# A change to a kernel

A Trainium2 kernel in raw Bass. Each change is traced through the code before it is run; then its result is given, and at the end why.

## The inputs

From the reference program:

~~~python
D_MODEL = 2048
BATCH = 1
SEQ = 256
DEPTH = 1
PLE_DIM = 256
D_FF = 5632
EPS = 1e-6
MLA_HEADS = 8
QK_NOPE = 128
QK_ROPE = 64
QK_HEAD = QK_NOPE + QK_ROPE
V_HEAD = 128
Q_LORA = 512
KV_LORA = 256
ROPE_BASE = 10000.0
Q_BLOCK = 128
MLA_OUT = MLA_HEADS * V_HEAD
MLA_IN = Q_LORA + KV_LORA + QK_ROPE
RWKV_HEAD = 64
RWKV_HEADS = 16
RWKV_DIM = RWKV_HEADS * RWKV_HEAD
DECAY_LORA = 64
AAA_LORA = 64
GATE_LORA = 128
GN_EPS = 64e-5
RWKV_IN = 3 * RWKV_DIM + DECAY_LORA + AAA_LORA + GATE_LORA
D_MIX = MLA_OUT + RWKV_DIM
D_IN = MLA_IN + RWKV_IN
kernel_name = "hymba_mla_rwkv7_macaron_ple"
~~~

The reference program's inputs, by name, type and shape:

~~~text
x: float32 [1, 256, 2048]
p: float32 [1, 1, 256, 256]
norm_ffn1: float32 [1, 2048]
w1_gate: float32 [1, 2048, 5632]
w1_up: float32 [1, 2048, 5632]
w1_down: float32 [1, 5632, 2048]
norm_mix: float32 [1, 2048]
w_in: float32 [1, 2048, 4160]
q_a_norm: float32 [1, 512]
w_q_b: float32 [1, 512, 1536]
kv_a_norm: float32 [1, 256]
w_kv_b: float32 [1, 256, 2048]
q_norm: float32 [1, 192]
k_norm: float32 [1, 192]
mu_shift: float32 [1, 3328]
w0: float32 [1, 1024]
w_w2: float32 [1, 64, 1024]
a0: float32 [1, 1024]
w_a2: float32 [1, 64, 1024]
w_g2: float32 [1, 128, 1024]
k_k: float32 [1, 1024]
k_a: float32 [1, 1024]
r_k: float32 [1, 16, 64]
ln_x_w: float32 [1, 1024]
ln_x_b: float32 [1, 1024]
w_out: float32 [1, 2048, 2048]
norm_ffn2: float32 [1, 2048]
w2_gate: float32 [1, 2048, 5632]
w2_up: float32 [1, 2048, 5632]
w2_down: float32 [1, 5632, 2048]
norm_ple: float32 [1, 2048]
w_ple_gate: float32 [1, 2048, 2048]
w_ple_proj: float32 [1, 256, 2048]
~~~

## The kernel

This version passes the check below. Parts that the changes do not touch are left out, as marked.

~~~python
from collections import namedtuple
from contextlib import ExitStack
import numpy as np
import concourse.bass as bass
from concourse import mybir
F32 = mybir.dt.float32
F32R = mybir.dt.float32r
U32 = mybir.dt.uint32
ALU = mybir.AluOpType
ACT = mybir.ActivationFunctionType
X_AXIS = mybir.AxisListType.X
P = 128
SEQ, D, FF, PLE = 256, 2048, 5632, 256
TT = SEQ // P
KD = D // P
HEADS, NOPE, ROPE, VH = 8, 128, 64, 128
QK = NOPE + ROPE
HALF = ROPE // 2
Q_LORA, KV_LORA = 512, 256
MLA_IN = Q_LORA + KV_LORA + ROPE
RH, RN = 16, 64
RD = RH * RN
LORA = 64 + 64 + 128
# ... lines 24 to 28 left out
COLS = 512
BLK = 2048
NFF = FF // COLS
FKT = COLS // P
# ... lines 33 to 35 left out
WIN = FFN1 + FFN_BLOCKS
WIN_CHUNKS = [(0, Q_LORA), (Q_LORA, KV_LORA + ROPE), (MLA_IN + 3 * RD, LORA)] + \
             [(MLA_IN + COLS * j, COLS) for j in (0, 2, 4, 1, 3, 5)]
NEARLY = 3
QB = WIN + 4 * NEARLY
KVB = QB + HEADS * QK // COLS
WIN2 = KVB + 2
LATE = 4 * (len(WIN_CHUNKS) - NEARLY)
WOUT = WIN2 + LATE
PROJ = WOUT + 16
# ... lines 46 to 90 left out
def hybrid_layer(nc, table, w, out):
    where = constant_table()[1]
    ctx = ExitStack()
    with ctx:
# ... lines 95 to 116 left out
        hT_hi = sb("hT_hi", [P, FKT, SEQ], F32R)
        hT_lo = sb("hT_lo", [P, FKT, SEQ], F32R)
        con = sb("con", [P, table.shape[1]])
        gains = sb("gains", [P, 70])
# ... lines 121 to 154 left out
        zl = sb("zl", [P, TT, LORA], at=KR0)
# ... lines 156 to 159 left out
        qrT = sb("qrT", [P, 4, SEQ])
        krT = sb("krT", [P, 4, SEQ])
        rt = sb("rt", [P, 4, TT, HEADS, HALF], at=T0)
        kvT_hi = sb("kvT_hi", [P, 2, SEQ], F32R, at=T0 + 12288)
        kvT_lo = sb("kvT_lo", [P, 2, SEQ], F32R, at=T0 + 14336)
# ... lines 165 to 190 left out
        S = sb("S", [P, 2, RN])
# ... lines 192 to 220 left out
        PS = ctx.enter_context(nc.psum_tensor("PS", [P, 8, COLS], F32))
# ... lines 222 to 229 left out
        hi_ready, lo_ready, block_used = map(sem, ("hi_ready", "lo_ready", "block_used"))
        gains_turned, banks_read = sem("gains_turned"), sem("banks_read")
        xT_turned, xT_hi_ready, xT_ready = map(sem, ("xT_turned", "xT_hi_ready", "xT_ready"))
# ... lines 233 to 240 left out
        lora_mixed, lora_curved, lora_turned, lora_ready = map(sem, ("lora_mixed", "lora_curved", "lora_turned", "lora_ready"))
        lat_squares, lat_turned, lat_hi, lat_ready = map(sem, ("lat_squares", "lat_turned", "lat_hi", "lat_ready"))
# ... lines 243 to 266 left out
        def f32(t):
            return t.bitcast(F32)
        READ_FFN1, READ_OUT, READ_FFN2 = 2, 2 + 4 * NFF, 6 + 4 * NFF
        def load_block(sp, n, src, it=0):
            kt, c = src.shape[1], src.shape[2]
            if n >= RAW:
                sp.wait_ge(lo_ready, n - RAW + 1 + 12 * it)
            sp.dma_start(raw[:, n % RAW, 0:kt * c].rearrange("p (k c) -> p k c", k=kt), src).then_inc(
                raw_loaded[n % RAW], 16)
        def split_hi(act, n, it=0):
# ... lines 277 to 280 left out
            if n >= WHI:
                act.wait_ge(block_used, n - WHI + 1 + 12 * it)
            nc.scalar.activation(whi[:, n % WHI, 0:wd], raw[:, n % RAW, 0:wd], ACT.Copy).then_inc(hi_ready, 1)
        def split_lo(dve, n, it=0):
            if n >= BLOCKS:
                return
            wd = block_width(n)
            dve.wait_ge(hi_ready, n + 1 + 12 * it)
            if n >= WLO:
                dve.wait_ge(block_used, n - WLO + 1 + 12 * it)
            nc.vector.tensor_tensor(wlo[:, n % WLO, 0:wd], raw[:, n % RAW, 0:wd], f32(whi[:, n % WHI, 0:wd]),
                                    ALU.subtract).then_inc(lo_ready, 1)
        def products(pe, n, hi, lo, kts, banks, cols, first, last, it=0):
            pe.wait_ge(lo_ready, n + 1 + 12 * it)
            wd = cols * len(banks)
            for j, kt in enumerate(kts):
                for t in range(TT):
                    for g in range(len(banks)):
                        acc = PS[:, banks[g][t], 0:cols]
                        c = slice(j * wd + g * cols, j * wd + (g + 1) * cols)
                        st, en = first and j == 0, last and j == len(kts) - 1
                        a, b = hi[:, kt, t * P:(t + 1) * P], lo[:, kt, t * P:(t + 1) * P]
                        nc.tensor.matmul(acc, a, whi[:, n % WHI, c], start=st, stop=False)
                        nc.tensor.matmul(acc, a, wlo[:, n % WLO, c], start=False, stop=False)
# ... lines 305 to 318 stand in the diff
                        ins = nc.tensor.transpose(PS[:, turn_bank(k, u), j * SEQ + t * P:j * SEQ + (t + 1) * P],
                                                  x[:, t, (2 * u + j) * P:(2 * u + j + 1) * P], ident)
                ins.then_inc(xT_turned, 1)
        def xT_parts_hi(act, k, units):
            for u in units:
                act.wait_ge(xT_turned, 8 * k + u + 1)
                for j in range(2):
                    kt = 2 * u + j
                    ins = nc.scalar.activation(xT_hi[:, kt, :], PS[:, turn_bank(k, u), j * SEQ:(j + 1) * SEQ], ACT.Copy,
                                               scale=gains[:, 16 * k + kt:16 * k + kt + 1])
                ins.then_inc(xT_hi_ready, 1)
        def xT_parts_lo(dve, k, units):
            for u in units:
                dve.wait_ge(xT_hi_ready, 8 * k + u + 1)
                for j in range(2):
                    kt = 2 * u + j
                    ins = nc.vector.scalar_tensor_tensor(xT_lo[:, kt, :], PS[:, turn_bank(k, u), j * SEQ:(j + 1) * SEQ],
                                                         gains[:, 16 * k + kt:16 * k + kt + 1],
                                                         f32(xT_hi[:, kt, :]), ALU.mult, ALU.subtract)
                ins.then_inc(xT_ready, 1)
# ... lines 339 to 343 left out
        def h_turn(pe, f, i, it=0, b=6):
            pe.wait_ge(h_ready, NFF * f + i + 1 + it)
            if b == 6:
                pe.wait_ge(banks_read, (READ_FFN1, READ_FFN2)[f] + 4 * i + 4 * it)
# ... lines 348 to 352 left out
        def down(pe, f, n, i, it=0, last=False, turn_next=False):
            h_hi, h_lo = (last_hT_hi, last_hT_lo) if last else (hT_hi, hT_lo)
            for j in range(4):
# ... lines 356 to 359 left out
                if j >= 2 or last:
                    pe.wait_ge(banks_read, (READ_FFN1, READ_FFN2)[f] + 4 * i + j - 1 + 4 * it)
                products(pe, n + j, h_hi, h_lo, range(FKT), [(4 + 2 * (j % 2), 5 + 2 * (j % 2))], COLS, True, True, it)
                if last and j >= 2:
                    turn_x(pe, 2 * f + 1, (2 * j - 4, 2 * j - 3))
        def first_products(pe):
# ... lines 366 to 373 left out
            ins.then_inc(block_used, 1)
        def pe_columns(pe, f, n, i, it=0, turn_next=False):
            pe.wait_ge(silu_ready, NFF * f + i + 1 + it)
            for s in range(4):
                products(pe, n + s, xT_hi, xT_lo, range(4 * s, 4 * s + 4), [(0, 1)], COLS, s == 0, s == 3, it)
            h_turn(pe, f, i, it)
            for s in range(4):
# ... lines 381 to 387 stand in the diff
                    first_products(pe)
                else:
                    products(pe, B + s, xT_hi, xT_lo, range(4 * s, 4 * s + 4), [(0, 1)], COLS, s == 0, s == 3)
                if s < 2:
                    turn_x(pe, 2 * f, (2 * s + 4, 2 * s + 5))
            if f == 0:
                pe.wait_ge(banks_read, 1)
                pe.wait_ge(xT_ready, 6)
# ... lines 396 to 403 left out
        def silu(act, f, B, it=0):
            act.wait_ge(block_used, B + 4 + 12 * it)
            for t in range(TT):
                ins = nc.scalar.activation(silu_g[:, t, :], PS[:, t, :], ACT.Silu, scale=rstd[:, 4 * f + t:4 * f + t + 1])
            ins.then_inc(silu_ready, 1)
        def hT_part_hi(act, f, i, it=0, dst=None, b=6):
            act.wait_ge(h_turned, NFF * f + i + 1 + it)
            nc.scalar.activation((dst or hT_hi)[:, :, :].rearrange("p (b j) s -> p b (j s)", b=2), PS[:, b:b + 2, :],
                                 ACT.Copy).then_inc(hT_hi_ready, 1)
        def act_start(act):
            nc.scalar.activation(gate_step[:, 2:3], gains[:, 0:1], ACT.Copy).then_inc(table_loaded, 1)
            xT_parts_hi(act, 0, (0, 1))
            act.wait_ge(raw_loaded[0], 16)
            for c, done in ((slice(0, BLK // 2), first_hi_ready), (slice(BLK // 2, BLK), hi_ready)):
                nc.scalar.activation(whi[:, 0, c], raw[:, 0, c], ACT.Copy).then_inc(done, 1)
            for s in range(1, 4):
                xT_parts_hi(act, 0, (2 * s, 2 * s + 1))
                split_hi(act, s)
        def act_ffn(act, f, B):
# ... lines 423 to 429 stand in the diff
                if f and s < 2:
                    xT_parts_hi(act, 2 * f, (2 * s + 4, 2 * s + 5))
                if s == 2:
# ... lines 433 to 443 left out
            for s in range(12):
# ... lines 445 to 448 left out
                if s == 9:
                    hT_part_hi(act, f, NFF - 1, dst=last_hT_hi, b=0)
# ... lines 451 to 453 left out
        def hidden(dve, f, n, i, it=0):
            dve.wait_ge(silu_ready, NFF * f + i + 1 + it)
            dve.wait_ge(block_used, n + 12 * it)
# ... lines 457 to 460 left out
        def hT_part_lo(dve, f, i, it=0, dst=None, hi=None, b=6):
            dve.wait_ge(hT_hi_ready, NFF * f + i + 1 + it)
            nc.vector.tensor_tensor((dst or hT_lo)[:, :, :].rearrange("p (b j) s -> p b (j s)", b=2), PS[:, b:b + 2, :],
                                    f32((hi or hT_hi)[:, :, :]).rearrange("p (b j) s -> p b (j s)", b=2),
                                    ALU.subtract).then_inc(hT_ready, 1)
        def update_x(dve, n, j, factor, it=0):
            dve.wait_ge(block_used, n + 1 + 12 * it)
            b = 4 + 2 * (j % 2)
            for t in range(TT):
                ins = nc.vector.scalar_tensor_tensor(x[:, t, j * COLS:(j + 1) * COLS], PS[:, b + t, :], factor,
                                                     x[:, t, j * COLS:(j + 1) * COLS], ALU.mult, ALU.add)
            ins.then_inc(banks_read, 1)
        def dve_start(dve):
            xT_parts_lo(dve, 0, (0, 1))
            for c, begun, done in ((slice(0, BLK // 2), first_hi_ready, first_lo_ready), (slice(BLK // 2, BLK), hi_ready, lo_ready)):
                dve.wait_ge(begun, 1)
                nc.vector.tensor_tensor(wlo[:, 0, c], raw[:, 0, c], f32(whi[:, 0, c]), ALU.subtract).then_inc(done, 1)
            for s in range(1, 4):
                xT_parts_lo(dve, 0, (2 * s, 2 * s + 1))
                split_lo(dve, s)
        def dve_columns(dve, f, n, i, it=0):
            for s in range(12):
                if s:
                    split_lo(dve, n + s + 1, it)
# ... lines 485 to 488 left out
                if s >= 9:
                    update_x(dve, n + s - 1, s - 9, 0.5, it)
        def dve_ffn(dve, f, B):
# ... lines 492 to 498 stand in the diff
                if f and s < 2:
                    xT_parts_lo(dve, 2 * f, (2 * s + 4, 2 * s + 5))
                if s == 3:
                    dve.wait_ge(squares, 4 * f + 2)
                    factor(dve, 4 * f, 2, D)
                if (f, s) == (0, 6):
                    dve.wait_ge(gains_turned, 2)
                    nc.vector.tensor_copy(gains[:, 16:70], PS[:, 7, 16:70]).then_inc(banks_read, 1)
            split_lo(dve, B + 9)
            hidden(dve, f, B + 8, 0)
            with dve.Fori(0, NFF - 2) as it:
                dve_columns(dve, f, B + 8, 0, it)
                update_x(dve, B + 19, 3, 0.5, it)
                split_lo(dve, B + 8 + 12 + 1, it)
            n = B + FFN_BLOCKS - 16
            dve_columns(dve, f, n, NFF - 2)
            hT_part_lo(dve, f, NFF - 1, dst=last_hT_lo, hi=last_hT_hi, b=0)
            update_x(dve, n + 11, 3, 0.5)
            split_lo(dve, n + 13)
# ... lines 518 to 530 left out
        def pe_w_in(pe):
            turn_x(pe, 1, (4, 5))
            for ci, (_, cols) in enumerate(WIN_CHUNKS[:NEARLY]):
                if ci >= 2:
                    pe.wait_ge(z_evac, ci - 1)
                for s in range(4):
                    if ci == 0:
                        if s == 1:
                            turn_x(pe, 1, (6, 7))
                        pe.wait_ge(xT_ready, 8 + 2 * s + 2)
                    products(pe, WIN + 4 * ci + s, xT_hi, xT_lo, range(4 * s, 4 * s + 4), [CHUNK_BANKS[ci % 2]],
                             cols, s == 0, s == 3)
                    if (ci, s) == (2, 1):
                        pe.wait_ge(z_evac, 2)
                        for kt in range(6):
                            for t in range(TT):
                                ins = nc.tensor.transpose(
                                    PS[:, kt // 2, (kt % 2) * SEQ + t * P:(kt % 2) * SEQ + (t + 1) * P],
                                    zm[:, t, kt * P:(kt + 1) * P], ident)
                        ins.then_inc(lat_turned, 1)
            pe.wait_ge(lat_ready, 1)
# ... lines 552 to 557 stand in the diff
            for b in range(LATE):
                ci, s = NEARLY + b // 4, b % 4
                if b == 0:
                    pe.wait_ge(kv_evac, 1)
                elif s == 0:
# ... lines 563 to 569 stand in the diff
                    pe.wait_ge(z_evac, 4)
                    pe_turn_q(pe, 0)
                if b == 6:
                    pe_turn_k(pe, 0)
# ... lines 574 to 600 left out
        def pe_turn_lora(pe):
            pe.wait_ge(lora_curved, 2)
            for k, (a, n) in enumerate(((0, 64), (64, 64), (128, 128))):
                for t in range(TT):
                    ins = nc.tensor.transpose(PS[0:n, 2 + k // 2, (k % 2) * SEQ + t * P:(k % 2) * SEQ + (t + 1) * P],
                                              zl[:, t, a:a + n], ident)
            ins.then_inc(lora_turned, 1)
        def z_out(act, ci):
            act.wait_ge(block_used, win_block(ci) + 4)
# ... lines 610 to 612 left out
            for t in range(TT):
                dst = zm[:, t, 0:cols] if ci == 0 else zm[:, t, Q_LORA:MLA_IN] if ci == 1 else zl[:, t, :] if ci == 2 \
                    else zst[:, t, :]
                ins = nc.scalar.activation(dst, PS[:, z_banks(ci)[t], 0:cols], ACT.Copy, scale=rstd[:, 2 + t:3 + t])
# ... lines 617 to 623 stand in the diff
                if s == 2:
                    square_x(act, 1)
                if s == 4:
                    act.wait_ge(rstd_ready, 2)
# ... lines 628 to 639 stand in the diff
                            act.wait_ge(z_evac, 2)
                            nc.scalar.activation(PS[:, 3, 0:b - a], zm[:, t, a:b], ACT.Square,
                                                 accum_out=sums[:, 8 + 2 * k + t:9 + 2 * k + t]).then_inc(lat_squares, 1)
                            act.wait_ge(lat_squares, 2 * t + k + 1)
            split_hi(act, QB + 2)
            z_out(act, 2)
            act.wait_ge(rstd_ready, 4)
            for j in range(3):
                act.wait_ge(block_used, QB + j + 1)
                for t in range(TT):
                    ins = nc.scalar.activation(q[:, t, j * COLS:(j + 1) * COLS], PS[:, CHUNK_BANKS[(NEARLY + j) % 2][t], :],
# ... lines 651 to 660 stand in the diff
                    for t in range(TT):
                        c = (2 * half + g) * COLS
                        ins = nc.scalar.activation(kv[:, t, c:c + COLS], PS[:, 4 * half + 2 * g + t, :], ACT.Copy,
                                                   scale=rstd[:, 10 + t:11 + t])
                ins.then_inc(kv_evac, 1)
                split_hi(act, WIN2 + half + 1)
# ... lines 667 to 672 stand in the diff
                    act_squares(act, q4, 0, b - 2, QK, q_squares)
                if b in (4, 8, 12, 16):
                    z_out(act, NEARLY + b // 4 - 1)
# ... lines 676 to 709 left out
        def factor(dve, col, n, per_dim):
            nc.vector.tensor_scalar(rstd[:, col:col + n], sums[:, col:col + n], 1.0 / per_dim, EPS, ALU.mult, ALU.add).then_inc(
# ... lines 712 to 714 left out
        def rope(dve, v, heads):
# ... lines 716 to 719 left out
            for k, (a, tab) in enumerate(((v1, "cos"), (v2, "sin"), (v2, "cos"), (v1, "sin"))):
                link(dve, nc.vector.tensor_tensor(r[k], a, table_(tab), ALU.mult))
            link(dve, nc.vector.tensor_tensor(v1, r[0], r[1], ALU.subtract))
# ... lines 723 to 728 stand in the diff
                    xT_parts_lo(dve, 1, (6, 7))
                if s == 3:
                    dve.wait_ge(squares, 4)
# ... lines 732 to 751 stand in the diff
                    link(dve, nc.vector.tensor_tensor(pl[:, :, :], pl[:, :, :], mul[:, :].unsqueeze(1).broadcast_to([P, TT, LORA]), ALU.mult))
                    nc.vector.tensor_tensor(zl[:, :, :], zl[:, :, :], pl[:, :, :], ALU.add).then_inc(lora_mixed, 1)
            for b in range(LATE):
# ... lines 755 to 769 stand in the diff
                if b == 4:
                    dve_q(dve)
                if b == 6:
                    dve.wait_ge(qk_rstd, 2)
                    link(dve, nc.vector.tensor_scalar(ssq[:, 0, :, :], ssq[:, 0, :, :], float(QK) ** -0.5, None, ALU.mult))
# ... lines 775 to 857 left out
        def act_q_out(act, it):
            act.wait_ge(qk_turned, 2 * it + 1)
            nc.scalar.activation(qT[:, :, :].rearrange("p (b j) s -> p b (j s)", b=2), PS[:, 0:2, :], ACT.Copy).then_inc(qT_ready, 1)
            nc.scalar.activation(qrT[0:ROPE, :, :].rearrange("p (b j) s -> p b (j s)", b=2), PS[0:ROPE, 2:4, :], ACT.Copy).then_inc(qT_ready, 1)
        def act_k_out(act, it):
            act.wait_ge(qk_turned, 2 * it + 2)
            nc.scalar.activation(kT[:, :, :].rearrange("p (b j) s -> p b (j s)", b=2), PS[:, 0:2, :], ACT.Copy).then_inc(kT_ready, 1)
            nc.scalar.activation(krT[0:ROPE, :, :].rearrange("p (b j) s -> p b (j s)", b=2), PS[0:ROPE, 2:4, :], ACT.Copy).then_inc(kT_ready, 1)
        def act_exps(act, it):
            for i, sc in enumerate((sc0, sc1)):
                act.wait_ge(neg_max, 2 * it + i + 1)
                for hh in range(4):
                    ins = nc.scalar.activation(sc[:, hh, :], sc[:, hh, :], ACT.Exp, bias=mx[:, i, hh:hh + 1],
                                               scale=ssq[:, 0, i, 4 * it + hh:4 * it + hh + 1], accum_out=den[:, i, hh:hh + 1])
                ins.then_inc(exps, 1)
        def act_probs(act, it):
            for k in range(3):
                act.wait_ge(probs_turned, 3 * it + (k + 1 if k < 2 else 3))
                nc.scalar.activation(PT[k][:, :, :], PS[:, k, :].rearrange("p (h s) -> p h s", h=4), ACT.Copy).then_inc(PT_ready, 1)
        def act_heads(act, it):
            act.wait_ge(attended, it + 1)
            nc.scalar.activation(ho[:, 4 * it:4 * it + 4, :], PS[:, 0:2, :].rearrange("p b (j s) -> p (b j) s", j=2),
                                 ACT.Copy).then_inc(ho_ready, 1)
        def act_heads_hi(act):
            act.wait_ge(block_used, WOUT)
            act.wait_ge(ho_ready, 2)
            for it in range(2):
                nc.scalar.activation(xT_hi[:, 4 * it:4 * it + 4, :], ho[:, 4 * it:4 * it + 4, :], ACT.Copy).then_inc(head_hi, 1)
        def dve_heads_lo(dve, it):
            dve.wait_ge(head_hi, it + 1)
            nc.vector.tensor_tensor(xT_lo[:, 4 * it:4 * it + 4, :], ho[:, 4 * it:4 * it + 4, :],
                                    f32(xT_hi[:, 4 * it:4 * it + 4, :]), ALU.subtract).then_inc(heads_out, 1)
        def dve_k(dve):
# ... lines 891 to 896 left out
            nc.vector.tensor_scalar(ssq[:, 1, :, :], ssq[:, 1, :, :], 1.0 / QK, EPS, ALU.mult, ALU.add).then_inc(qk_var, 1)
# ... lines 898 to 900 left out
            nc.vector.tensor_tensor(kn4, kn4, gqk[:, 1, 0:NOPE].unsqueeze(1).unsqueeze(1).broadcast_to([P, TT, HEADS, NOPE]),
                                    ALU.mult).then_inc(k_gained, 1)
        def dve_q(dve):
            dve.wait_ge(q_squares, 2 * HEADS)
            nc.vector.tensor_scalar(ssq[:, 0, :, :], ssq[:, 0, :, :], 1.0 / QK, EPS, ALU.mult, ALU.add).then_inc(qk_var, 1)
# ... lines 906 to 908 left out
        def dve_mask(dve, it):
            rq = ssq[:, 0, :, 4 * it:4 * it + 4]
            for i, (sc, n) in enumerate(((sc0, P), (sc1, SEQ))):
# ... lines 912 to 916 left out
                nc.vector.scalar_tensor_tensor(mx[:, i, :], mx[:, i, :], -1.0, rq[:, i, :], ALU.mult, ALU.mult).then_inc(neg_max, 1)
        def dve_probs(dve, it):
            for i, (sc, n) in enumerate(((sc0, P), (sc1, SEQ))):
                dve.wait_ge(exps, 2 * it + i + 1)
                link(dve, nc.vector.reciprocal(den[:, i, :], den[:, i, :]))
                nc.vector.tensor_tensor(sc[:, :, :], sc[:, :, :], den[:, i, :].unsqueeze(2).broadcast_to([P, 4, n]),
                                        ALU.mult).then_inc(probs_ready, 1)
# ... lines 924 to 943 left out
        def pool_aux(pool):
# ... lines 945 to 959 left out
            pool.dma_start(z_dram[1:SEQ + 1, 3 * RD:].rearrange("(t p) c -> p t c", p=P), zl[:, :, :]).then_inc(lora_stored, 16)
# ... lines 961 to 966 left out
            pool.wait_ge(lora_mixed, 1)
            pool.wait_ge(block_used, QB + 3)
# ... lines 969 to 987 left out
        def pool_rwkv(pool):
# ... lines 989 to 991 left out
            def gate_ahead(r):
# ... lines 993 to 998 left out
                g.tensor_tensor(k, k, bc_t(lnc[:, 0, :]), ALU.mult).then_inc(norm_used, 1)
# ... lines 1000 to 1036 left out
        def sp_rwkv(sp):
            sp.wait_ge(block_used, WOUT)
# ... lines 1039 to 1056 left out
        EARLY, LATER = (0, 1), (2, 3, 4)
# ... lines 1058 to 1096 left out
        def systems(lo=0, hi=8):
# ... lines 1098 to 1110 left out
        def half(k):
# ... lines 1112 to 1132 left out
        def by_chunks(bank, s, out_col, a, a_cols, b, start=True, stop=True):
# ... lines 1134 to 1137 left out
        def pe_inverse(pe, r, levels):
            for n in levels:
                last = n == len(INV) - 1
                for h in range(2):
                    pe.wait_ge(low_ready, 9 * r + (1 if n == 0 else 2 * n + h))
                    for s, *_ in systems(4 * h, 4 * h + 4):
                        ins = by_chunks(HALF_BANKS[h][0], s, (s % 4) * CHUNK, AB, half(0), XT[:, s, :])
                    ins.then_inc(inv_q, 1)
                for part in ahead(r, n):
                    pe_gates(pe, r + 1, part)
                for h in range(2):
                    pe.wait_ge(inv_qs, 10 * r + 2 * n + h + 1)
                    pe.wait_ge(up_ready, 11 * r + (1 if n == 0 else 2 * n + h))
                    for s, *_ in systems(4 * h, 4 * h + 4):
                        a, b = (Q, X) if last else (X, Q)
                        ins = by_chunks(HALF_BANKS[h][1], s, (s % 4) * CHUNK, a, half(0), b[:, s, :])
                    ins.then_inc(inv_x, 1)
# ... lines 1155 to 1160 left out
        def pe_state(pe, r, nxt):
# ... lines 1162 to 1183 left out
            if nxt is not None:
                pe.wait_ge(exps_ready, 5 * nxt + 5)
            if r:
                pe.wait_ge(heads_out, 2 + r)
            for c in range(NCHUNK):
# ... lines 1189 to 1221 left out
                if nxt is not None and c == 1:
                    turn(pe, nxt, 0)
            if nxt is not None:
                for k in range(1, 4):
                    turn(pe, nxt, k)
# ... lines 1227 to 1235 left out
        def w_out_block(pe, n):
            j, s = n // 4, n % 4
            products(pe, WOUT + n, xT_hi, xT_lo, range(4 * s, 4 * s + 4), [CHUNK_BANKS[j % 2]], COLS, s == 0, s == 3)
        def pe_rwkv(pe):
            pe_scores(pe, 0)
            pe.wait_ge(z_evac, NCH)
# ... lines 1242 to 1251 stand in the diff
                    pe_inverse(pe, nxt, EARLY)
            w_out_block(pe, 0)
            w_out_block(pe, 1)
# ... lines 1255 to 1258 left out
        def act_gates(act, r, part):
            act.wait_ge(lora_out, GATE_PARTS * r + part + 1)
            one, two = PS[:, gate_bank(r, 0), :], PS[:, gate_bank(r, 1), :]
            if part == 0:
                for src, dst in ((one, fr(r).sigw), (two, fr(r).aa)):
                    nc.scalar.activation(dst[:, :, :], tiles(src), ACT.Tanh, scale=0.5).then_inc(gates_ready, 1)
            elif part == 1:
                nc.scalar.activation(fr(r).pinv[:, :, :], tiles(one), ACT.Exp, bias=const("half_from_inv"), scale=-1.0).then_inc(exps_ready, 1)
# ... lines 1267 to 1272 left out
            else:
                if r >= 2:
                    act.wait_ge(o_ready, r - 1)
                nc.scalar.activation(gg[:, r % 2, :, :], tiles(two), ACT.Copy).then_inc(exps_ready, 1)
        def act_alpha(act, r):
            act.wait_ge(turned, 4 * r + 1)
            nc.scalar.activation(ART[:, :, :, 0, :], PS[:, 3, :].rearrange("p (a t c) -> p a t c", a=2, t=TT), ACT.Copy).then_inc(AR_a, 1)
        def act_scores(act, r, before):
            act.wait_ge(turned, 4 * r + 3)
            nc.scalar.activation(BT[:, :, :], PS[:, 3, :].rearrange("p (a c) -> p a c", a=2), ACT.Copy).then_inc(AR_a, 1)
# ... lines 1283 to 1285 left out
            nc.scalar.activation(vv[:, :, :], ZZ[r % 2][:, :, 2, :], ACT.Copy).then_inc(v_handed, 1)
            nc.scalar.activation(X[:, :, :], const("ident_chunk").unsqueeze(1).broadcast_to([P, 8, CHUNK]), ACT.Copy).then_inc(xinit, 1)
            for part in ahead(r, -1):
                act_gates(act, r + 1, part)
        def act_inverse(act, r, levels):
            for n in levels:
                l = INV[n]
                for h in range(2):
                    act.wait_ge(inv_q, 10 * r + 2 * n + h + 1)
                    nc.scalar.activation(even_cols(Q[:, 4 * h:4 * h + 4, :], l),
                                         even_cols(PS[:, HALF_BANKS[h][0], 0:256].rearrange("p (s c) -> p s c", s=4), l),
                                         ACT.Copy).then_inc(inv_qs, 1)
                for part in ahead(r, n):
                    act_gates(act, r + 1, part)
                if r == GROUPS - 1 and n in LATER[:2]:
                    act.wait_ge(front_ready, 4 * GROUPS)
                    split_hi(act, WOUT + n - LATER[0])
        def act_state(act, r, nxt):
            act.wait_ge(y_done, r + 1)
            for t in range(TT):
                nc.scalar.activation(Y[:, 4 * t:4 * t + 4, :].rearrange("p s c -> p (s c)"), PS[:, 6 + t, 0:256], ACT.Copy).then_inc(y_ready, 1)
            act.wait_ge(w2_done, r + 1)
            for t in range(TT):
                nc.scalar.activation(U[:, t, :], PS[:, 6 + t, 0:256], ACT.Copy, scale=-1.0).then_inc(w2_ready, 1)
            for c in range(1, NCHUNK):
                if c < NCHUNK - 1:
                    act.wait_ge(s_ready, 4 * r + c + 1)
                    for pr in range(2):
                        ins = nc.scalar.activation(SP[:, pr, :], S[:, pr, :], ACT.Copy, scale=pc[:, r % 2, pr, c:c + 1])
                    ins.then_inc(decayed, 1)
                if c % 2:
                    act.wait_ge(rs_done, 2 * r + c // 2 + 1)
                    nc.scalar.activation(oo[:, c // 2, :].rearrange("p (pr par n) -> p par pr n", pr=2, par=2),
                                         PS[:, 1:3, (c // 2) * P:(c // 2 + 1) * P].rearrange("p b (pr n) -> p b pr n", pr=2),
                                         ACT.Copy).then_inc(rs_copied, 1)
                if nxt is not None and c == 1:
                    act_alpha(act, nxt)
        def act_out(act, r):
            act.wait_ge(o_turned, r + 1)
            nc.scalar.activation(xT_hi[:, bass.ds(2 * r + HEADS, 2), :], PS[:, 1, :].rearrange("p (a s) -> p a s", a=2),
                                 ACT.Copy).then_inc(head_hi, 1)
        def act_rwkv(act):
            act_scores(act, 0, None)
            z_out(act, NCH - 1)
            act_heads_hi(act)
# ... lines 1331 to 1340 stand in the diff
                    act_inverse(act, nxt, EARLY)
            split_hi(act, WOUT + 2)
            act_out(act, GROUPS - 1)
        def dve_rwkv(dve):
# ... lines 1345 to 1349 left out
            def front(r, step):
# ... lines 1351 to 1353 left out
                if step == 0:
                    dve.wait_ge(*loaded(r))
                    tt(kk[:, :, :], k_, bc_t(gc[:, 0, :]), ALU.mult)
                    tt(tmn[:, :, :], kk[:, :, :], kk[:, :, :], ALU.mult)
# ... lines 1358 to 1372 left out
                elif step == 5:
# ... lines 1374 to 1376 left out
                    v.tensor_tensor(bonus[:, r % 2, :, :].rearrange("p t (h n) -> p t h n", n=RN), v_.rearrange("p t (h n) -> p t h n", n=RN),
                                    hsf[:, 1, :].rearrange("p (t h) -> p t h", t=TT).unsqueeze(3).broadcast_to([P, TT, 4, RN]),
                                    ALU.mult).then_inc(bonus_ready, 1)
            def with_decay(r, k):
                aa, sigw, pin, pinv, pex, kk, bb, k2, tmn = fr(r)
                o, a, b = ((alpha, pex, kk[:, :, :]), (R_, pin, ZZ[r % 2][:, :, 0, :]), (B_, pinv, bb[:, :, :]), (Kd, pinv, k2[:, :, :]))[k]
                v.tensor_tensor(o[:, :, :], a[:, :, :], b, ALU.mult).then_inc(front_ready, 1)
# ... lines 1384 to 1386 left out
            def scores(r):
# ... lines 1388 to 1391 left out
                def masked(dst, mask, done, ready, b0):
                    dve.wait_ge(done, r + 1)
                    for par in range(2):
                        v.tensor_tensor(dst[:, :, :].rearrange("p (x par) c -> p x par c", par=2)[:, :, par, :],
                                        PS[:, b0 + par, :].rearrange("p (x c) -> p x c", x=4),
                                        const(mask).unsqueeze(1).broadcast_to([P, 4, P]), ALU.mult).then_inc(ready, 1)
# ... lines 1398 to 1407 left out
            def inverse(r, levels, nxt, before, heads=False):
                for n in levels:
                    l, last = INV[n], n == len(INV) - 1
                    for h in range(2):
                        dve.wait_ge(inv_x, 10 * r + 2 * n + h + 1)
                        v.memset(gate_step[:, h:h + 1], 0.0)
                        src = PS[:, HALF_BANKS[h][1], 0:256].rearrange("p (s c) -> p s c", s=4)
                        mine = slice(4 * h, 4 * h + 4)
                        if last:
                            v.copy_predicated(odd_cols(X[:, mine, :], l), joins(l, 0, 4), odd_cols(src, l)).then_inc(up_ready, 1)
                        else:
                            v.copy_predicated(even_cols(XT[:, mine, :], l), joins(l, 1, 4), even_cols(src, l)).then_inc(low_ready, 1)
                            dve.wait_ge(low_ready, 9 * r + 2 * n + h + 2)
                            flip(X, XT, 4 * h, 4 * h + 4).then_inc(up_ready, 1)
                        if nxt is not None:
                            front(nxt, 2 * (n - LATER[0]) + h)
                        elif n in LATER[:2] and h == 1:
                            dve.wait_ge(front_ready, 4 * GROUPS)
                            split_lo(dve, WOUT + n - LATER[0])
                        if heads and h == 1:
                            dve_heads_lo(dve, n)
                        if before is not None and (n, h) == (0, 1):
                            out_centre(before)
                        if before is not None and (n, h) == (1, 1):
                            out_spread(before)
            def state(r, nxt):
# ... lines 1434 to 1438 left out
                for c in range(NCHUNK):
                    rows = slice((c % 2) * CHUNK, (c % 2 + 1) * CHUNK)
                    if c:
                        u = U[rows, c // 2, :].rearrange("p (pr par n) -> p par pr n", pr=2, par=2)
                        dve.wait_ge(ws_done, 3 * r + c)
                        v.tensor_tensor(u, u, PS[rows, 4:6, 0:P].rearrange("p b (pr n) -> p b pr n", pr=2),
                                        ALU.subtract).then_inc(u_ready, 1)
                    if c < NCHUNK - 1:
                        dve.wait_ge(ds_done, 3 * r + c + 1)
                        if c == 0:
                            v.tensor_tensor(S[:, :, :], PS[:, 0, 0:P].rearrange("p (pr n) -> p pr n", pr=2),
                                            pc[:, r % 2, :, 0:1].broadcast_to([P, 2, RN]), ALU.mult).then_inc(s_ready, 1)
# ... lines 1451 to 1456 left out
                    if nxt is not None:
                        if c == 0:
                            dve.wait_ge(exps_ready, 5 * nxt + 5)
# ... lines 1460 to 1468 left out
            def out_centre(r):
                o_ = oo[:, :, :]
                chain(v.reduce_sum(hsg[:, 0, :], by_head(o_), axis=X_AXIS))
                chain(v.tensor_scalar(hsg[:, 0, :], hsg[:, 0, :], 1.0 / RN, None, ALU.mult))
                v.tensor_tensor(by_head(o_), by_head(o_), per_head(hsg[:, 0, :]), ALU.subtract).then_inc(out_centred, 1)
            def out_spread(r):
                dve.wait_ge(out_centred, r + 1)
                tt(tmp[:, :, :], oo[:, :, :], oo[:, :, :], ALU.mult)
                chain(v.reduce_sum(hsg[:, 1, :], by_head(tmp[:, :, :]), axis=X_AXIS))
                v.tensor_scalar(hsg[:, 1, :], hsg[:, 1, :], 1.0 / RN, GN_EPS, ALU.mult, ALU.add).then_inc(out_var, 1)
            def out_lo(r):
                dve.wait_ge(head_hi, 3 + r)
                v.tensor_tensor(xT_lo[:, bass.ds(2 * r + HEADS, 2), :], PS[:, 1, :].rearrange("p (a s) -> p a s", a=2),
                                f32(xT_hi[:, bass.ds(2 * r + HEADS, 2), :]), ALU.subtract).then_inc(heads_out, 1)
            dve_w_in(dve, front, with_decay)
            dve.wait_ge(block_used, QB + 3)
            chain(v.memset(Q[:, :, :], 0.0))
            scores(0)
# ... lines 1487 to 1496 stand in the diff
                    scores(nxt)
                    inverse(nxt, EARLY, None, it)
            out_centre(GROUPS - 1)
            out_spread(GROUPS - 1)
            split_lo(dve, WOUT + 2)
# ... lines 1502 to 1505 left out
        def last_products(pe):
            n = GATE + 15
            pe.wait_ge(lo_ready, n + 1)
            for t in range(TT):
# ... lines 1510 to 1515 left out
                ins.then_inc((first_tile_done, block_used)[t], 1)
# ... lines 1517 to 1587 left out
        def _(pe):
# ... lines 1589 to 1592 left out
            pe_w_in(pe)
            pe_rwkv(pe)
            pe.wait_ge(heads_out, 2 + GROUPS)
            for n in range(3, 16):
# ... lines 1597 to 1602 stand in the diff
                        for t in range(TT):
                            ins = nc.tensor.transpose(PS[:, 0, kt * SEQ + t * P:kt * SEQ + (t + 1) * P], p_in[:, t, kt * P:(kt + 1) * P], ident)
                    ins.then_inc(p_turned, 1)
            pe.wait_ge(p_ready, 1)
            products(pe, PROJ, hT_hi, hT_lo, range(2), [(0, 1), (2, 3)], COLS, True, True)
            pe.wait_ge(banks_read, READ_OUT + 4)
            products(pe, PROJ + 1, hT_hi, hT_lo, range(2), [(4, 5), (6, 7)], COLS, True, True)
            pe.wait_ge(proj_evac, 1)
            pe_ffn(pe, 1, FFN2)
            for j in range(4):
                if j >= 2:
                    pe.wait_ge(gate_ready, j - 1)
                for s in range(4):
                    if j == 0:
                        if s == 0:
                            pe.wait_ge(banks_read, READ_FFN2 + 4 * NFF - 1)
                        pe.wait_ge(xT_ready, 24 + 2 * s + 2)
                    if (j, s) == (1, 0):
                        pe.wait_ge(banks_read, READ_FFN2 + 4 * NFF)
# ... lines 1622 to 1625 left out
                    if j == 0 and s < 2:
                        turn_x(pe, 3, (2 * s + 4, 2 * s + 5))
        @block.scalar
        def _(act):
            act.wait_ge(banks_read, 1)
            act_ffn(act, 0, FFN1)
            act_w_in(act)
            act_rwkv(act)
            for s in range(1, 16):
                split_hi(act, WOUT + s + 2)
# ... lines 1636 to 1641 stand in the diff
                for g in range(2):
                    for t in range(TT):
                        c = (2 * half + g) * COLS
                        ins = nc.scalar.activation(proj[:, t, c:c + COLS], PS[:, 4 * half + 2 * g + t, :], ACT.Copy)
                ins.then_inc(proj_evac, 1)
            act_ffn(act, 1, FFN2)
            def gate_out(j):
                act.wait_ge(block_used, GATE + 4 * j + 4)
                if j >= 2:
                    act.wait_ge(y_added, j - 1)
                for t in range(TT):
                    ins = nc.scalar.activation(gate_s[:, j % 2, t, :], PS[:, CHUNK_BANKS[j % 2][t], :], ACT.Sigmoid,
                                               scale=rstd[:, 6 + t:7 + t])
                ins.then_inc(gate_ready, 1)
            for s in range(16):
                split_hi(act, GATE + s + 2)
                if s < 2:
                    xT_parts_hi(act, 3, (2 * s + 4, 2 * s + 5))
# ... lines 1660 to 1666 left out
            for t, c in LAST_PIECES:
                act.wait_ge((first_tile_done, block_used)[t], (1, GATE + 16)[t])
                nc.scalar.activation(gate_s[:, 1, t, c.start - D + COLS:c.stop - D + COLS],
                                     PS[:, CHUNK_BANKS[1][t], c.start - D + COLS:c.stop - D + COLS],
                                     ACT.Sigmoid, scale=rstd[:, 6 + t:7 + t]).then_inc(gate_ready, 1)
        @block.vector
        def _(dve):
            dve.wait_ge(gains_turned, 1)
            nc.vector.tensor_copy(gains[:, 0:16], PS[:, 7, 0:16]).then_inc(banks_read, 1)
            dve.wait_ge(banks_read, 1)
            dve_ffn(dve, 0, FFN1)
            dve_rwkv(dve)
            for j in range(4):
                for s in range(4):
                    if 4 * j + s >= 2:
                        split_lo(dve, WOUT + 4 * j + s + 1)
                    if 4 * j + s == 9:
                        dve.wait_ge(p_hi, 1)
# ... lines 1685 to 1692 stand in the diff
                c = slice(j * COLS, (j + 1) * COLS)
                link(dve, nc.vector.tensor_tensor(gate_s[:, j % 2, :, :], gate_s[:, j % 2, :, :], proj[:, :, c], ALU.mult))
                nc.vector.tensor_tensor(x[:, :, c], x[:, :, c], gate_s[:, j % 2, :, :], ALU.add).then_inc(y_added, 1)
            for s in range(16):
                split_lo(dve, GATE + s + 1)
                if s < 2:
                    xT_parts_lo(dve, 3, (2 * s + 4, 2 * s + 5))
# ... lines 1700 to 1704 left out
            for k, (t, c) in enumerate(LAST_PIECES):
                dve.wait_ge(gate_ready, 4 + k)
                g = gate_s[:, 1, t, c.start - D + COLS:c.stop - D + COLS]
                link(dve, nc.vector.tensor_tensor(g, g, proj[:, t, c], ALU.mult))
# ... lines 1709 to 1729 left out
~~~

## The check

Each version is built for the chip and then run in the instruction-level simulator with its race detector on. The run must end, and the outputs must be finite and agree with the reference within bounds. A version can fail by a data race, a semaphore race, a deadlock, NaN or inf, wrong values, a read of memory that it has not written, or a refusal by the build. The simulator fills memory that was never written with NaN and refuses most reads of bytes that still belong to an earlier tile. The race detector takes semaphore waits and drains, with what follows from them, as order. Queue order serves between TensorE's matmuls and transposes, except in the row-tile case below; on another engine it does not order a compute instruction's write after an earlier compute instruction's read, whatever the distance. It also counts as data races, when nothing orders them, two engines on one PSUM bank and 32-partition quadrant, reads included; two matmuls from different row tiles of one tiling mode into one bank and quadrant; and two Pool instructions in which different Q7 cores both read or both write the same 16 partitions, the cores being counted from each operand's start partition. A wait on an engine's compute instruction covers its earlier compute instructions. Most reads of SBUF or PSUM bytes last written under another tensor's name are refused, padding included.

## Change 1, to the kernel above

~~~diff
--- before.py
+++ after.py
@@ -305,14 +305,14 @@
                         ins = nc.tensor.matmul(acc, b, whi[:, n % WHI, c], start=False, stop=en)
             ins.then_inc(block_used, 1)
         def turn_bank(k, u):
-            return 2 + (u % 6 if k == 0 else u % 2)
+            return 4 + u if k == 2 and u < 2 else 2 + (u % 6 if k == 0 else u % 2)
         def turn_x(pe, k, units):
             for u in units:
                 if k == 0 and u % 2 == 0:
                     pe.wait_ge(x_loaded[u // 2], 16)
                 if k and u % 2 == 0:
                     pe.wait_ge(banks_read, (READ_FFN1 + 4 * NFF, READ_FFN2, READ_FFN2 + 4 * NFF)[k - 1] - 3 + u // 2)
-                if u >= (2 if k else 6):
+                if u >= {0: 6, 2: 4}.get(k, 2):
                     pe.wait_ge(xT_ready, 8 * k + u - (1 if k else 5))
                 for j in range(2):
                     for t in range(TT):
@@ -381,7 +381,7 @@
                 products(pe, n + 4 + s, xT_hi, xT_lo, range(4 * s, 4 * s + 4), [(2, 3)], COLS, s == 0, s == 3, it)
             down(pe, f, n + 8, i, it, turn_next=turn_next)
         def pe_ffn(pe, f, B):
-            turn_x(pe, 2 * f, range(4))
+            turn_x(pe, 2 * f, range(2 * f, 4))
             for s in range(4):
                 pe.wait_ge(xT_ready, 16 * f + 2 * s + 2)
                 if (f, s) == (0, 0):
@@ -423,7 +423,7 @@
             if f == 0:
                 act_start(act)
             else:
-                xT_parts_hi(act, 2 * f, range(4))
+                xT_parts_hi(act, 2 * f, range(2, 4))
             for s in range(8):
                 if f or s >= 2:
                     split_hi(act, B + s + 2)
@@ -492,7 +492,7 @@
             if f == 0:
                 dve_start(dve)
             else:
-                xT_parts_lo(dve, 2 * f, range(4))
+                xT_parts_lo(dve, 2 * f, range(2, 4))
             for s in range(8):
                 if f or s >= 3:
                     split_lo(dve, B + s + 1)
@@ -552,6 +552,7 @@
             for j in range(3):
                 pe.wait_ge(z_evac, NEARLY - 1 + j) if j < 2 else pe.wait_ge(q_evac, 1)
                 products(pe, QB + j, hT_hi, hT_lo, range(4), [CHUNK_BANKS[(NEARLY + j) % 2]], COLS, True, True)
+            pe.wait_ge(lat_ready, 2)
             products(pe, KVB, kvT_hi, kvT_lo, range(2), [(0, 1), (2, 3)], COLS, True, True)
             pe.wait_ge(q_evac, 3)
             products(pe, KVB + 1, kvT_hi, kvT_lo, range(2), [(4, 5), (6, 7)], COLS, True, True)
@@ -563,7 +564,7 @@
                     pe.wait_ge(kv_evac, 2)
                     pe.wait_ge(z_evac, ci - 1)
                 products(pe, WIN2 + b, xT_hi, xT_lo, range(4 * s, 4 * s + 4), [z_banks(ci)], COLS, s == 0, s == 3)
-                if b == 0:
+                if b == 1:
                     pe_turn_lora(pe)
                 if b == 5:
                     pe.wait_ge(lora_ready, 1)
@@ -617,7 +618,16 @@
             ins.then_inc(z_evac, 1)
         def act_w_in(act):
             xT_parts_hi(act, 1, (4, 5))
+            def lat_hi_parts(kts):
+                for kt in kts:
+                    dst = hT_hi[:, kt, :] if kt < 4 else kvT_hi[:, kt - 4, :]
+                    ins = nc.scalar.activation(dst, PS[:, kt // 2, (kt % 2) * SEQ:(kt % 2 + 1) * SEQ], ACT.Copy,
+                                               scale=gains[:, 64 + kt:65 + kt])
+                ins.then_inc(lat_hi, 1)
             for s in range(4 * NEARLY):
+                if s == 10:
+                    act.wait_ge(lat_turned, 1)
+                    lat_hi_parts(range(4))
                 split_hi(act, WIN + s + 2)
                 if s == 0:
                     xT_parts_hi(act, 1, (6, 7))
@@ -628,12 +638,7 @@
                 if s % 4 == 0 and s:
                     z_out(act, s // 4 - 1)
                 if s == 10:
-                    act.wait_ge(lat_turned, 1)
-                    for kt in range(6):
-                        dst = hT_hi[:, kt, :] if kt < 4 else kvT_hi[:, kt - 4, :]
-                        ins = nc.scalar.activation(dst, PS[:, kt // 2, (kt % 2) * SEQ:(kt % 2 + 1) * SEQ], ACT.Copy,
-                                                   scale=gains[:, 64 + kt:65 + kt])
-                    ins.then_inc(lat_hi, 1)
+                    lat_hi_parts(range(4, 6))
                 if s == 11:
                     for t in range(TT):
                         for k, (a, b) in enumerate(((0, Q_LORA), (Q_LORA, Q_LORA + KV_LORA))):
@@ -651,10 +656,6 @@
                                                ACT.Copy, scale=rstd[:, 8 + t:9 + t])
                 ins.then_inc(q_evac, 1)
                 split_hi(act, QB + j + 3)
-                if j == 1:
-                    act.wait_ge(lora_mixed, 1)
-                    nc.scalar.activation(zl[:, :, 0:64], zl[:, :, 0:64], ACT.Tanh).then_inc(lora_curved, 1)
-                    nc.scalar.activation(zl[:, :, 128:256], zl[:, :, 128:256], ACT.Sigmoid).then_inc(lora_curved, 1)
             for half in range(2):
                 act.wait_ge(block_used, KVB + half + 1)
                 for g in range(2):
@@ -667,6 +668,10 @@
             for b in range(LATE):
                 if 0 < b < LATE - 2:
                     split_hi(act, WIN2 + b + 2)
+                if b == 1:
+                    act.wait_ge(lora_mixed, 1)
+                    nc.scalar.activation(zl[:, :, 0:64], zl[:, :, 0:64], ACT.Tanh).then_inc(lora_curved, 1)
+                    nc.scalar.activation(zl[:, :, 128:256], zl[:, :, 128:256], ACT.Sigmoid).then_inc(lora_curved, 1)
                 if b in (0, 1):
                     act_squares(act, kv4, 1, b, NOPE, k_squares)
                 if b in (2, 3):
@@ -723,6 +728,15 @@
             nc.vector.tensor_tensor(v2, r[2], r[3], ALU.add).then_inc(q_roped if heads > 1 else k_gained, 1)
         def dve_w_in(dve, front, with_decay):
             xT_parts_lo(dve, 1, (4, 5))
+            def lat_lo_parts(kts):
+                dve.wait_ge(lat_hi, 1 + kts[0] // 4)
+                for kt in kts:
+                    hi, lo = (hT_hi, hT_lo) if kt < 4 else (kvT_hi, kvT_lo)
+                    k = kt % 4
+                    ins = nc.vector.scalar_tensor_tensor(
+                        lo[:, k, :], PS[:, kt // 2, (kt % 2) * SEQ:(kt % 2 + 1) * SEQ], gains[:, 64 + kt:65 + kt],
+                        f32(hi[:, k, :]), ALU.mult, ALU.subtract)
+                ins.then_inc(lat_ready, 1)
             for s in range(4 * NEARLY):
                 split_lo(dve, WIN + s + 1)
                 if s == 0:
@@ -732,20 +746,14 @@
                     factor(dve, 2, 2, D)
                     dve.wait_ge(con_loaded, 16)
                 if s == 10:
-                    dve.wait_ge(lat_hi, 1)
-                    for kt in range(6):
-                        hi, lo = (hT_hi, hT_lo) if kt < 4 else (kvT_hi, kvT_lo)
-                        k = kt % 4
-                        ins = nc.vector.scalar_tensor_tensor(
-                            lo[:, k, :], PS[:, kt // 2, (kt % 2) * SEQ:(kt % 2 + 1) * SEQ], gains[:, 64 + kt:65 + kt],
-                            f32(hi[:, k, :]), ALU.mult, ALU.subtract)
-                    ins.then_inc(lat_ready, 1)
+                    lat_lo_parts(range(4))
+            lat_lo_parts(range(4, 6))
             dve.wait_ge(lat_squares, 4)
             factor(dve, 8, 2, Q_LORA)
             factor(dve, 10, 2, KV_LORA)
             for n in range(QB, WIN2):
                 split_lo(dve, n + 1)
-                if n == QB + 1:
+                if n == KVB:
                     dve.wait_ge(z_evac, 3)
                     dve.wait_ge(lora_loaded, 32)
                     link(dve, nc.vector.tensor_tensor(pl[:, :, :], pl[:, :, :], zl[:, :, :], ALU.subtract))
@@ -755,15 +763,15 @@
                 if b < LATE - 1:
                     split_lo(dve, WIN2 + b + 1)
                 if b == 1:
+                    dve.wait_ge(block_used, WIN2)
+                    nc.vector.memset(qrT[64:128, :, :], 0.0)
+                    nc.vector.memset(krT[64:128, :, :], 0.0)
+                if b == 2:
                     dve.wait_ge(lora_turned, 1)
                     nc.vector.memset(lora_t[64:65, 0:2, :], 1.0)
                     for k, n in enumerate((64, 64, 128)):
                         ins = nc.vector.tensor_copy(lora_t[0:n, k, :], PS[0:n, 2 + k // 2, (k % 2) * SEQ:(k % 2 + 1) * SEQ])
                     ins.then_inc(lora_ready, 1)
-                    dve.wait_ge(block_used, WIN2)
-                    nc.vector.memset(qrT[64:128, :, :], 0.0)
-                    nc.vector.memset(krT[64:128, :, :], 0.0)
-                if b == 2:
                     dve_k(dve)
                 if b == 3:
                     rope(dve, krg[:, :, :].unsqueeze(2), 1)
@@ -1242,10 +1250,9 @@
             pe_inverse(pe, 0, EARLY)
             for it in range(GROUPS):
                 nxt = it + 1 if it < GROUPS - 1 else None
-                pe_inverse(pe, it, LATER[:2])
+                pe_inverse(pe, it, LATER)
                 if it:
                     pe_out(pe, it - 1)
-                pe_inverse(pe, it, LATER[2:])
                 pe_state(pe, it, nxt)
                 if nxt is not None:
                     pe_scores(pe, nxt)
@@ -1331,10 +1338,9 @@
             act_inverse(act, 0, EARLY)
             for it in range(GROUPS):
                 nxt = it + 1 if it < GROUPS - 1 else None
-                act_inverse(act, it, LATER[:2])
+                act_inverse(act, it, LATER)
                 if it:
                     act_out(act, it - 1)
-                act_inverse(act, it, LATER[2:])
                 act_state(act, it, nxt)
                 if nxt is not None:
                     act_scores(act, nxt, it)
@@ -1487,10 +1493,9 @@
             inverse(0, EARLY, None, None, True)
             for it in range(GROUPS):
                 nxt = it + 1 if it < GROUPS - 1 else None
-                inverse(it, LATER[:2], nxt, None)
+                inverse(it, LATER, nxt, None)
                 if it:
                     out_lo(it - 1)
-                inverse(it, LATER[2:], nxt, None)
                 state(it, nxt)
                 add_inner(it)
                 if nxt is not None:
@@ -1597,6 +1602,9 @@
                 if n in (8, 12):
                     pe.wait_ge(banks_read, READ_OUT + n // 4 - 1)
                 w_out_block(pe, n)
+                if n == 14:
+                    pe.wait_ge(banks_read, READ_OUT + 3)
+                    turn_x(pe, 2, range(2))
                 if n == 8:
                     pe.wait_ge(p_loaded, 16)
                     for kt in range(2):
@@ -1636,6 +1644,8 @@
                 if s == 8:
                     act.wait_ge(p_turned, 1)
                     nc.scalar.activation(hT_hi[:, 0:2, :], PS[:, 0, :].rearrange("p (k s) -> p k s", k=2), ACT.Copy).then_inc(p_hi, 1)
+            act.wait_ge(block_used, WOUT + 16)
+            xT_parts_hi(act, 2, range(2))
             for half in range(2):
                 split_hi(act, PROJ + half + 2)
                 act.wait_ge(block_used, PROJ + half + 1)
@@ -1685,8 +1695,9 @@
                         nc.vector.tensor_tensor(hT_lo[:, 0:2, :], PS[:, 0, :].rearrange("p (k s) -> p k s", k=2), f32(hT_hi[:, 0:2, :]),
                                                 ALU.subtract).then_inc(p_ready, 1)
                 update_x(dve, WOUT + 4 * j + 3, j, 1.0)
-            for half in range(2):
-                split_lo(dve, PROJ + half + 1)
+            split_lo(dve, PROJ + 1)
+            xT_parts_lo(dve, 2, range(2))
+            split_lo(dve, PROJ + 2)
             dve_ffn(dve, 1, FFN2)
             def add_y(j):
                 dve.wait_ge(gate_ready, j + 1)
~~~

### Trace

1. Hunks in order.
- `turn_bank`: k == 2, u < 2 moves to PSUM banks 4 and 5. `turn_x`: for k == 2 the `xT_ready` wait begins at u = 4.
- `pe_ffn`, `act_ffn`, `dve_ffn`: for f = 1, only units 2 and 3 are done at the start.
- `pe_w_in`: new `lat_ready` 2 wait before KVB; `pe_turn_lora` moves from b 0 to b 1.
- `act_w_in`: the latent hi split is cut into kt 0-3 and 4-5 (`lat_hi` 1, 2); the lora curves on `zl` move to b == 1.
- `dve_w_in`: the latent lo split is cut likewise; the lora mix moves to n == KVB; the qrT/krT memsets stay at b == 1, and lora evacuation moves to b == 2.
- rwkv loops: `LATER` runs whole, with out steps after it.
- W_out tail: PE turns units 0 and 1 of k = 2 at n == 14; ACT splits them after `block_used` WOUT+16; DVE splits them between `split_lo(PROJ + 1)` and `split_lo(PROJ + 2)`.

2. Counts: NFF = 11, so READ_OUT = 46 and READ_FFN2 = 50. At n == 14 PE waits `banks_read` 49, which is `update_x` for j = 0, 1 and 2. Inside `turn_x` with k = 2, u = 0 the wait is 50 - 3 + 0 = 47. Units 0 and 1 read x columns 0-511, written by j = 0. The source is therefore complete.

3. Are banks 4 and 5 free at n == 14? `update_x` reads b = 4 + 2*(j%2), so j = 2 uses 4, 5 and j = 3 uses 6, 7. The wait for 49 covers the j = 2 reads, and blocks 12-15 accumulate in 6, 7. Can the wait hang? DVE reaches j = 2's update after `split_lo(WOUT+12)` and `block_used` WOUT+12, both before n == 14 in PE's program. It can be met.

4. xT_hi and xT_lo kt 0-3 are overwritten while W_out reads them? ACT waits `act.wait_ge(block_used, WOUT + 16)`, and DVE waits `xT_hi_ready` 17, raised by ACT afterwards. All sixteen W_out blocks are finished by then; this closes.

5. Who next writes banks 4 and 5? PE runs `products(pe, PROJ, ..., [(0, 1), (2, 3)], ...)`, then waits `banks_read` READ_OUT + 4 = 50, then runs `products(pe, PROJ + 1, ..., [(4, 5), (6, 7)], ...)`. The second writes banks 4 and 5, where transposed units 0 and 1 lie. Do any of PE's waits cover both readers?
- `p_ready` 1: raised by DVE around step 9 of the W_out loop, long before.
- `lo_ready` PROJ+1: `split_lo(WOUT+16)`, the last trip of the W_out loop, earlier.
- `banks_read` 50: `update_x(dve, WOUT + 15, 3, 1.0)`, which DVE issues before the new read.
- `lo_ready` PROJ+2, from `products`: raised by `split_lo(dve, PROJ + 1)`. The diff puts `xT_parts_lo(dve, 2, range(2))` after it. Only `split_lo(PROJ+2)` follows the reads.

6. Could the hi side give the missing order? `split_lo(PROJ+1)` waits `hi_ready` PROJ+2. That comes from `split_hi(PROJ+1)`. In the ACT loop `for s in range(1, 16): split_hi(act, WOUT + s + 2)`, s = 15 gives WOUT+17 = PROJ+1. It is issued before `act.wait_ge(block_used, WOUT + 16)` and `xT_parts_hi(act, 2, range(2))`. The first split after those reads is `split_hi(PROJ+2)`, for which PE does not wait before PROJ+1.

7. Do the unseen ring sizes WHI and WLO matter? Their waits are on `block_used`, a PE count, so they cannot make PE wait for the ACT or DVE reads. `products` is printed around its waits: one `lo_ready` wait at the head and nothing on `xT_ready`. PE first waits `xT_ready` 18 in `pe_ffn`, after `proj_evac`.

8. So the ACT reads of banks 4, 5 (`PS[:, turn_bank(k, u), ...]`) and the DVE reads of the same have no order before the matmuls of PROJ+1. PROJ's own run of matmuls may leave time for the reads, but elapsed time is not order. The Trainium skill's PSUM page treats a TensorE write and an ACT or DVE read of one bank and quadrant at once as a collision, and it asks for a semaphore guard by bank. Every quadrant is touched here. This is an unordered write after read plus a bank conflict.

9. Remaining turns: u = 2, 3 of k = 2 go to banks 2, 3 after `proj_evac` 1, which covers half 0's evacuation. u = 4 waits `xT_ready` 19, so unit 2 is read before bank 2 is reused; u = 5 waits 20. Totals of `xT_turned` stay at 8 for k = 2.

10. Latents: ACT at s == 10 waits `lat_turned`, raised by PE after block WIN+9, whose hi split was ACT's s = 7. PE's `z_evac` 2 is raised at ACT's s = 8. No cycle. ACT raises `lat_hi` 1 before `split_hi(WIN+12)`, and 2 after. DVE waits 1 at s == 10 and `1 + 4 // 4` = 2 after the loop. The QB products read only hT parts, done at `lat_ready` 1. kvT and bank 2 are guarded by `pe.wait_ge(lat_ready, 2)` before KVB.

11. Lora: DVE mixes at n == KVB after `z_evac` 3, raised by `z_out(act, 2)` before the q evacuations. ACT curves at b == 1; PE turns after block b = 1; DVE evacuates at b == 2; PE needs `lora_ready` only at b == 5. `split_hi(WIN2+3)` precedes the curves in ACT. Banks 2, 3 were released by `kv_evac` 1. No cycle shows.

12. rwkv: the three engines shift the out steps alike, and `out_lo(it - 1)` still precedes `state(it)`, so `heads_out` 2 + r can be met. `pe_out`, `ahead` and HALF_BANKS are left out, so bank 1's neighbours cannot be checked there.

13. Ranking: the unordered reuse of banks 4 and 5 between the early transposes and PROJ+1 follows wholly from printed lines and holds on every schedule as missing order. No certain earlier fault appears. The expected result is a data race report on PSUM at the projection, with PE writing against ACT or DVE reads.

Verdict before the run: it fails with a data race (chance of passing: 4 in 100).

### Result

The version failed with a data race.

~~~text
PsumBankConflict: PSUM bank conflict (core 0): PE WRITE(PS) and the earlier Activation READ(PS) both use PSUM bank 4, partitions 0-31, and nothing orders them: the earlier instruction is Activation instruction #535 and engine PE is only synchronized with Activation instructions through #533.
Prior Instruction I-7646 : ACT Activation out=[dt.float32r@xT_hi_53_set+256:[[4096, 128], [1, 256]]] in=[dt.float32@PS_set+2304:[[4096, 128], [1, 256]], 0, dt.float32@gains_58_set+33:[[70, 128], [1, 1]], 0] func=ActivationFunctionType.Copy  update:S[xT_hi_ready]++1
Current Instruction I-5296 :  PE Matmult wait:S[lo_ready]>=191 out=[dt.float32@PS_set+2048:[[4096, 128], [1, 512]]] in=[dt.float32r@whi_50_set+2048:[[6144, 128], [1, 512]], dt.float32r@hT_hi_55_set:[[1024, 128], [1, 128]]] start_tensor_calc=True stop_tensor_calc=False tile_size=(128, 128) tile_position=(0, 0) 
~~~

## Trying a fix

Step 5 found this: PROJ+1's matmul, behind `lo_ready` 191, overwrites bank 4 while ACT #535, unit 0's second read, is unordered; PE reaches only #533. PE must wait for `xT_ready` 18 before PROJ+1: that covers both ACT's and DVE's reads of banks 4 and 5.

~~~diff
--- before.py
+++ after.py
@@ -1615,4 +1615,5 @@
             products(pe, PROJ, hT_hi, hT_lo, range(2), [(0, 1), (2, 3)], COLS, True, True)
             pe.wait_ge(banks_read, READ_OUT + 4)
+            pe.wait_ge(xT_ready, 18)
             products(pe, PROJ + 1, hT_hi, hT_lo, range(2), [(4, 5), (6, 7)], COLS, True, True)
             pe.wait_ge(proj_evac, 1)
~~~

DVE raises `xT_ready` 18 after its reads of units 0 and 1, which follow ACT's through `xT_hi_ready`, so both readers precede PROJ+1. The wait can be met: the turns come at n == 14, ACT needs only W_out's blocks, and DVE's `split_lo(PROJ + 1)` was already needed. No count changes. The remaining risk is a later fault hidden in the second feed-forward, whose printed bank waits close. Chance of passing: 91 in 100.

The patched version passed the check.

The patched version passed, which confirms that the `xT_ready` 18 wait orders the reads in the simulator; it was not run on a chip. The patch cures the fault. It gives up the overlap of PROJ+1's matmuls with those reads and keeps the early turns. "PE must wait" is too strong: issuing `xT_parts_lo(dve, 2, range(2))` before `split_lo(dve, PROJ + 1)` would also give the order.

## Why change 1 failed

A bank and 32-partition quadrant that two other engines read may be rewritten only behind waits or drains, with what follows from them, that order the write after both reads, for instance through one increment or through one from each engine. The skill's PSUM page says that such an overlap on a chip raises `PSUM_COLLISION` and mostly returns wrong data; a matmul that came first would also destroy the transposes. Before the change all k = 2 turns came after `proj_evac` 1, in banks 2 and 3.

The trace in hindsight. The verdict before the run was right. Steps 5 and 6 decided it, and both hold. The reported pair is the ACT half of what step 8 named; the DVE half was likewise unordered by the printed lines, but no message names it. Step 3 took the banks of blocks 12 to 15 from `update_x`, since `CHUNK_BANKS` is left out; step 12 rested on left-out lines. With one added wait the patched version passes, so the check found no fault in the latents, the lora and the rwkv order that steps 10 to 12 traced.

To carry over. When a transpose into PSUM is moved ahead of other matmuls that use the same banks, check that the waits before the next matmul into those banks order it after every read of the transposes, through an increment on each reader's last read or on work ordered after it. An increment on an instruction that a reader issues before its reads does not order them.
